# A change to a kernel

A Trainium2 kernel in Tile for eight cores. Each change is traced through the code before it is run; then its result is given, and at the end why.

## The inputs

From the reference program:

~~~python
D_MODEL = 2048
BATCH = 1
SEQ = 512
DEPTH = 1
CHUNK = 64
D_RNN = D_MODEL
LRU_HEADS = 8
LRU_BLOCK = D_RNN // LRU_HEADS
LRU_C = 8.0
CONV_W = 4
D_POOL = D_MODEL // 2
POOL_WINDOWS = (2, 4, 8, 16)
POOL_GROUPS = len(POOL_WINDOWS)
POOL_GW = D_POOL // POOL_GROUPS
N_BRANCH = 2
D_IN = 2 * D_RNN + D_POOL + N_BRANCH * D_MODEL
D_FF = 5632
FFN_CONV_W = 3
N_ADA = 6
EPS = 1e-6
kernel_name = "hybrid_rglru_pool_streaming_trunk"
_drawn_inputs = setup_float32
def setup_float32(seed: int = 0) -> dict:
    key = jax.random.key(0)
    ks = jax.random.split(key, 32)
    L, D = DEPTH, D_MODEL
    f32 = jnp.float32
    def nrm(k, shape, fan_in, mult=1.0):
        return jax.random.normal(k, shape, f32) * (mult * fan_in ** -0.5)
    def small(k, shape, s=0.02):
        return jax.random.normal(k, shape, f32) * s
    u = jax.random.uniform(ks[10], (L, D_RNN), f32, 0.9, 0.999)
    sig = u ** (1.0 / LRU_C)
    lam = jnp.log(sig) - jnp.log1p(-sig)
    return {
        "x": jax.random.normal(ks[0], (BATCH, SEQ, D), f32),
        "c": jax.random.normal(ks[1], (BATCH, D), f32),
        "ada_w": nrm(ks[2], (L, D, N_ADA * D), D, 0.5),
        "ada_b": small(ks[3], (L, N_ADA * D)),
        "norm_mix_g": 1.0 + small(ks[4], (L, D)),
        "w_in": nrm(ks[5], (L, D, D_IN), D),
        "b_in": small(ks[6], (L, D_IN)),
        "conv_w": nrm(ks[7], (L, CONV_W, D_RNN), CONV_W),
        "conv_b": small(ks[8], (L, D_RNN)),
        "lru_wa": nrm(ks[9], (L, LRU_HEADS, LRU_BLOCK, LRU_BLOCK), LRU_BLOCK),
        "lru_ba": small(ks[11], (L, D_RNN)),
        "lru_wx": nrm(ks[12], (L, LRU_HEADS, LRU_BLOCK, LRU_BLOCK), LRU_BLOCK),
        "lru_bx": small(ks[13], (L, D_RNN)),
        "lru_lambda": lam,
        "pool_w": nrm(ks[14], (L, POOL_GROUPS, POOL_GW, POOL_GW), POOL_GW),
        "pool_b": small(ks[15], (L, D_POOL)),
        "pool_scale": 1.0 + small(ks[16], (L, D_POOL), 0.1),
        "proj_a": nrm(ks[17], (L, D_RNN, D), D_RNN),
        "proj_b": nrm(ks[18], (L, D_POOL, D), D_POOL),
        "w_out": nrm(ks[19], (L, D, D), D),
        "norm_ffn_g": 1.0 + small(ks[20], (L, D)),
        "w_up": nrm(ks[21], (L, D, 2 * D_FF), D),
        "ffn_conv_w": nrm(ks[22], (L, FFN_CONV_W, 2 * D_FF), FFN_CONV_W),
        "ffn_conv_b": small(ks[23], (L, 2 * D_FF)),
        "w_down": nrm(ks[24], (L, D_FF, D), D_FF),
        "final_g": 1.0 + small(ks[25], (D,)),
    }
def setup_float32(seed=0):
    import zlib
    import numpy as np
    out = dict(_drawn_inputs(seed))
    spreads = {}
    factors = {'norm_mix_g': 8.0,
     'b_in': 4.934,
     'conv_b': 4.944,
     'lru_wa': 2.674,
     'lru_ba': 45.294,
     'lru_bx': 21.689,
     'pool_b': 22.136,
     'pool_scale': 3.803,
     'norm_ffn_g': 8.0,
     'ffn_conv_b': 8.0,
     'final_g': 2.718}
    for name, (base, spread) in spreads.items():
        noise = np.random.default_rng([zlib.crc32(name.encode()), seed]).standard_normal(out[name].shape)
        drawn = base * np.exp(spread * noise) if base else spread * noise
        out[name] = jnp.asarray(drawn.astype(out[name].dtype))
    for name, factor in factors.items():
        out[name] = (out[name] * factor).astype(out[name].dtype)
    return out
def setup_inputs():
    return {k: jnp.asarray(v).astype(jnp.bfloat16) for k, v in setup_float32(0).items()}
~~~

## The kernel

This version passes the check below.

~~~python
import numpy as np
import ml_dtypes
import concourse.bass as bass
import concourse.tile as tile
from concourse import mybir
AX = ("core_a", "core_b", "hbm")
ACT = mybir.ActivationFunctionType
ALU = mybir.AluOpType
BF = mybir.dt.bfloat16
F32 = mybir.dt.float32
GROUPS = [list(range(8))]
EPS = 1e-6
PE_ = mybir.EngineType.PE
POOL_ = mybir.EngineType.Pool
SP_ = mybir.EngineType.SP
ACT_ = mybir.EngineType.Activation
def input_shard_spec():
    return {
        "conv_w": (None, None, AX),
        "conv_b": (None, AX),
        "lru_wa": (None, AX, None, None),
        "lru_wx": (None, AX, None, None),
        "lru_ba": (None, AX),
        "lru_bx": (None, AX),
        "lru_lambda": (None, AX),
        "proj_a": (None, None, AX),
        "proj_b": (None, None, AX),
        "w_out": (None, None, AX),
        "norm_ffn_g": (None, AX),
        "pool_w": (None, ("core_a", "core_b"), None, "hbm"),
        "pool_b": (None, AX),
        "pool_scale": (None, AX),
        "w_down": (None, AX, None),
    }
def _tables():
    wins = [2, 4, 8, 16]
    pt = np.zeros((8, 128, 24), np.float32)
    for r in range(8):
        w = wins[r // 2]
        for l, lv in enumerate((1, 2, 4, 8)):
            pt[r, :, l] = 1.0 if w > lv else 0.0
        pt[r, :, 4] = 1.0 / w
        for t in range(16):
            pt[r, :, 8 + t] = w / min(t + 1, w)
    sel = np.zeros((128, 8, 128), np.float32)
    for R in range(8):
        for a in range(16):
            for cb in range(8):
                sel[R * 16 + a, cb, a * 8 + cb] = 1.0
    bo = np.zeros((128, 128), np.float32)
    for q in range(128):
        for s in range(128):
            bo[q, s] = 1.0 / 2048 if q // 8 == s // 8 else 0.0
    sel8 = np.zeros((8, 128), np.float32)
    for q in range(128):
        sel8[q % 8, q] = 1.0
    return pt, sel.reshape(128, 1024), bo, sel8
def kernel(tc, ins, outs):
    nc = tc.nc
    out = outs[0]
    pid = nc.partition_id()
    pt_np, sel_np, bo_np, sel8_np = _tables()
    bf = ml_dtypes.bfloat16
    d_pt = nc.inline_tensor(pt_np, name="pooltab")
    d_sel = nc.inline_tensor(sel_np.astype(bf), name="selbig")
    d_bo = nc.inline_tensor(bo_np, name="blockones")
    d_sel8 = nc.inline_tensor(sel8_np, name="sel8")
    d_id = nc.inline_tensor(np.eye(128, dtype=np.float32).astype(bf), name="ident")
    import contextlib
    es = contextlib.ExitStack()
    with es:
        cp = es.enter_context(tc.tile_pool(name="const", bufs=1))
        wp = es.enter_context(tc.tile_pool(name="wts", bufs=1))
        ap_ = es.enter_context(tc.tile_pool(name="acts", bufs=1))
        tp = es.enter_context(tc.tile_pool(name="tmp", bufs=2))
        wq = es.enter_context(tc.tile_pool(name="wq", bufs=9))
        pp = es.enter_context(tc.tile_pool(name="psum", bufs=8, space=bass.MemoryType.PSUM))
        def ps(dt=F32, w=512):
            return pp.tile([128, w], dt, tag="ps", name="ps")
        es.enter_context(tc.manual_schedule(engines={PE_, POOL_, SP_, ACT_}))
        xall = ap_.tile([128, 4, 2048], BF, name="xall", tag="R1")
        xn = [xall[:, t, :] for t in range(4)]
        c16 = cp.tile([16, 128], BF, name="c16")
        nc.sync.dma_start(out=c16[:], in_=ins["c"][0].rearrange("(r p) -> r p", p=128))
        nc.scalar.dma_start(out=xn[0], in_=ins["x"][0, 0:128, :])
        ident = cp.tile([128, 128], BF, name="ident")
        nc.sync.dma_start(out=ident[:], in_=d_id[:, :])
        nc.scalar.dma_start(out=xn[1], in_=ins["x"][0, 128:256, :])
        for t in (2, 3):
            nc.sync.dma_start(out=xn[t], in_=ins["x"][0, t * 128 : (t + 1) * 128, :])
        vg28 = cp.tile([28, 128], BF, name="vg28")
        nc.scalar.dma_start(out=vg28[0:16, :], in_=ins["norm_mix_g"][0].rearrange("(r p) -> r p", p=128))
        nc.scalar.dma_start(
            out=vg28[16:28, :],
            in_=ins["ada_b"][0].rearrange("(s c) -> s c", s=6)[:, bass.ds(pid * 256, 256)].rearrange("s (r p) -> s r p", p=128),
        )
        adav = ins["ada_w"][0].rearrange("(j p) (s c) -> p j s c", p=128, s=6)
        ada = {}
        def hold(dst, src):
            nc.vector.tensor_copy(dst, src)
        def ada_load(sg, split=1, gate=None, pool=None):
            t = (pool or wq).tile([128, 16, 256], BF, name=f"ada{sg}", tag="w8" if pool is None else "R0")
            q = 16 // split
            if gate is not None:
                hold(t[0:1, 0, 0:1], gate)
            for i in range(split):
                nc.sync.dma_start(
                    out=t[:, i * q : (i + 1) * q, :], in_=adav[:, i * q : (i + 1) * q, sg, bass.ds(pid * 256, 256)]
                )
            ada[sg] = t
        ada_load(1, 2)
        ada_load(0, 2)
        v2a = cp.tile([21, 128], BF, name="v2a")
        v2b = cp.tile([8, 128], BF, name="v2b")
        v3 = cp.tile([64, 128], BF, name="v3")
        nc.vector.memset(v3[:], 0.0)
        def rows(v2, eng, r0, n, src):
            eng.dma_start(out=v2[r0 : r0 + n, :], in_=src.rearrange("(r p) -> r p", p=128))
        b_in = ins["b_in"][0]
        nc.gpsimd.dma_start(out=v2a[0:8, :], in_=ins["conv_w"][0].rearrange("k (r p) -> (k r) p", p=128))
        rows(v2a, nc.gpsimd, 8, 2, ins["conv_b"][0])
        nc.gpsimd.dma_start(
            out=v2a[16:20, :],
            in_=b_in[0:4096].rearrange("(s c) -> s c", s=2)[:, bass.ds(pid * 256, 256)].rearrange("s (r p) -> s r p", p=128),
        )
        rows(v2a, nc.gpsimd, 20, 1, b_in[bass.ds(pid * 128 + 4096, 128)])
        rows(v2a, nc.gpsimd, 10, 2, ins["lru_ba"][0])
        rows(v2a, nc.gpsimd, 12, 2, ins["lru_bx"][0])
        rows(v2a, nc.gpsimd, 14, 2, ins["lru_lambda"][0])
        w_in = ins["w_in"][0].rearrange("(j p) c -> p j c", p=128)
        def wload(name, src, ncol, split=1, gate=None):
            t = wq.tile([128, 16, ncol], BF, name=name, tag="w8") if ncol == 256 else ap_.tile([128, 16, ncol], BF, name=name, tag="X")
            q = 16 // split
            for i in range(split):
                if gate is not None and i == split - 1:
                    hold(t[0:1, i * q, 0:1], gate)
                nc.sync.dma_start(out=t[:, i * q : (i + 1) * q, :], in_=src[:, i * q : (i + 1) * q, :])
            return t
        ones8 = cp.tile([8, 128], F32, name="ones8")
        nc.vector.memset(ones8[:], 1.0 / 2048)
        epst = cp.tile([128, 1], F32, name="epst")
        nc.vector.memset(epst[:], EPS)
        onesb = cp.tile([128, 1], BF, name="onesb")
        nc.vector.memset(onesb[:], 1.0)
        cact = cp.tile([16, 128], BF, name="cact")
        nc.scalar.activation(cact[:], c16[:], ACT.Silu)
        identf = cp.tile([128, 128], F32, name="identf")
        nc.vector.tensor_copy(identf[:], ident[:])
        pst = ps(BF)
        nc.tensor.transpose(pst[:, 0:16], cact[:], ident[0:16, 0:16])
        cT = cp.tile([128, 16], BF, name="cT")
        nc.vector.tensor_copy(cT[:], pst[:, 0:16])
        vg = cp.tile([128, 28], F32, name="vg")
        nc.tensor.transpose(pst[:, 16:44], vg28[:], ident[0:28, 0:28])
        nc.vector.tensor_copy(vg[:], pst[:, 16:44])
        hT = ap_.tile([128, 16, 512], BF, name="hT", tag="H")
        sst_ = []
        jnk = ap_.tile([128, 2, 2048], BF, name="jnk", tag="PT")
        def xnorm(t):
            junk = jnk[:, t % 2, :]
            ss = tp.tile([128, 1], F32, name="ssx", bufs=4)
            if t < 2:
                nc.vector.tensor_tensor_reduce(
                    out=junk, in0=xn[t], in1=xn[t], scale=1.0 / 2048, scalar=0.0, op0=ALU.mult, op1=ALU.add, accum_out=ss[:]
                )
            else:
                nc.scalar.activation(junk, xn[t], ACT.Square, scale=float(2048 ** -0.5), accum_out=ss[:])
            sst_.append(ss)
        def xnorm2(t):
            ss = sst_[t]
            rr = tp.tile([128, 1], F32, name="rrx")
            nc.scalar.activation(rr[:], ss[:], ACT.Sqrt, bias=epst[:])
            nc.vector.reciprocal(rr[:], rr[:])
            nc.vector.tensor_scalar(out=xn[t], in0=xn[t], scalar1=rr[:], scalar2=None, op0=ALU.mult)
        def xtrans(t):
            for q in range(4):
                p = ps(BF)
                for i in range(4):
                    j = q * 4 + i
                    nc.tensor.transpose(p[:, i * 128 : (i + 1) * 128], xn[t][:, j * 128 : (j + 1) * 128], ident[:])
                dst = hT[:, q * 4 : q * 4 + 4, t * 128 : (t + 1) * 128]
                src = p[:].rearrange("p (i f) -> p i f", i=4)
                if t >= 2 and q % 2:
                    nc.scalar.copy(dst, src)
                else:
                    nc.vector.tensor_copy(dst, src)
        xnorm(0)
        xnorm2(0)
        xnorm(1)
        xnorm2(1)
        xnorm(2)
        xnorm2(2)
        xnorm(3)
        xnorm2(3)
        xtrans(0)
        xtrans(1)
        def matvec(sg, dst):
            wt = ada[sg]
            p = [ps(), ps()]
            for j in range(16):
                for m in range(2):
                    nc.tensor.matmul(
                        p[m][:, 0:1], lhsT=wt[:, j, m * 128 : (m + 1) * 128], rhs=cT[:, j : j + 1],
                        start=(j == 0), stop=(j == 15),
                    )
            for m in range(2):
                nc.vector.tensor_add(dst[:, m : m + 1], p[m][:, 0:1], vg[:, 16 + 2 * sg + m : 17 + 2 * sg + m])
        modo = cp.tile([128, 6, 2], F32, name="modo")
        matvec(1, modo[:, 0, :])
        xtrans(2)
        matvec(0, modo[:, 1, :])
        xtrans(3)
        modall = ap_.tile([128, 8, 2, 2], F32, name="modall")
        with tc.collective(replica_groups=GROUPS, shared_outs=[modall[:]], sems=1) as cc:
            sm = cc.sems
            inc = cc.remote_dma_broadcast_einops(modall[:], modo[:, 0:2, :], remote_sem=sm[0], repeat="R p s m -> S p R s m")
            cc.wait_inc(sm[0], inc, acquire=[modall[:]])
        nc.gpsimd.dma_start(
            out=v2b[0:4, :],
            in_=b_in[5120:9216].rearrange("(s c) -> s c", s=2)[:, bass.ds(pid * 256, 256)].rearrange("s (r p) -> s r p", p=128),
        )
        rows(v2b, nc.gpsimd, 4, 2, ins["norm_ffn_g"][0])
        rows(v2b, nc.gpsimd, 6, 1, ins["pool_b"][0])
        rows(v2b, nc.gpsimd, 7, 1, ins["pool_scale"][0])
        pwo = wp.tile([128, 2, 128], BF, name="pwo")
        nc.gpsimd.dma_start(out=pwo[:], in_=ins["pool_w"][0, 0].rearrange("(j p) c -> p j c", p=128))
        xo = ap_.tile([128, 4, 256], BF, name="xo", tag="S0")
        nc.gpsimd.dma_start(
            out=xo[:], in_=ins["x"][0].rearrange("(t p) c -> p t c", p=128)[:, :, bass.ds(pid * 256, 256)]
        )
        fcw, fcb = ins["ffn_conv_w"][0], ins["ffn_conv_b"][0].rearrange("(k c) -> k c", k=1)
        for k0, src in ((0, fcw), (3, fcb)):
            nk = src.shape[0]
            for base, off in ((0, 0), (20, 5632)):
                nc.gpsimd.dma_start(
                    out=v3[base + k0 * 5 : base + (k0 + nk) * 5, :],
                    in_=src[:, bass.ds(pid * 704 + off, 640)].rearrange("k (r p) -> k r p", p=128),
                )
            nc.gpsimd.dma_start(
                out=v3[40 + k0 : 40 + k0 + nk, :].rearrange("k (h c) -> k h c", h=2),
                in_=src.rearrange("k (h c) -> k h c", h=2)[:, :, bass.ds(pid * 704 + 640, 64)],
            )
        selbig = cp.tile([128, 8, 128], BF, name="selbig")
        nc.gpsimd.dma_start(out=selbig[:], in_=d_sel[:, :].rearrange("p (c q) -> p c q", c=8))
        bo = cp.tile([128, 128], F32, name="bo")
        nc.gpsimd.dma_start(out=bo[:], in_=d_bo[:, :])
        sel8 = cp.tile([8, 128], F32, name="sel8")
        nc.gpsimd.dma_start(out=sel8[:], in_=d_sel8[:, :])
        fg8 = cp.tile([8, 256], BF, name="fg8")
        nc.gpsimd.dma_start(out=fg8[:], in_=ins["final_g"].rearrange("(r p) -> r p", p=256))
        w_xr = wload("w_xr", w_in[:, :, bass.ds(pid * 256, 256)], 256, split=2, gate=modo[0:1, 1, 0:1])
        wa = wp.tile([128, 2, 256], BF, name="wa")
        nc.sync.dma_start(out=wa[:], in_=ins["lru_wa"][0, 0].rearrange("(j p) c -> p j c", p=128))
        wx = wp.tile([128, 2, 256], BF, name="wx")
        nc.sync.dma_start(out=wx[:], in_=ins["lru_wx"][0, 0].rearrange("(j p) c -> p j c", p=128))
        pooltab = cp.tile([128, 24], F32, name="pooltab")
        nc.sync.dma_start(out=pooltab[:], in_=d_pt[bass.ds(pid, 1), :, :].rearrange("o p f -> (o p) f"))
        w_pl = wload("w_pl", w_in[:, :, bass.ds(pid * 128 + 4096, 128)], 128)
        w_g = wload("w_g", w_in[:, :, bass.ds(pid * 256 + 2048, 256)], 256)
        gs1 = cp.tile([128, 8, 2], F32, name="gs1")
        nc.vector.scalar_tensor_tensor(
            out=gs1[:], in0=modall[:, :, 0, :], scalar=1.0, in1=vg[:, 0:16].rearrange("p (r m) -> p r m", m=2),
            op0=ALU.add, op1=ALU.mult,
        )
        sh1 = modall[:, :, 1, :]
        for j in range(16):
            g1, b1 = gs1[:, j // 2, j % 2 : j % 2 + 1], sh1[:, j // 2, j % 2 : j % 2 + 1]
            if j in (9, 12, 15):
                nc.scalar.activation(hT[:, j, :], hT[:, j, :], ACT.Identity, bias=b1, scale=g1)
            else:
                nc.vector.tensor_scalar(out=hT[:, j, :], in0=hT[:, j, :], scalar1=g1, scalar2=b1, op0=ALU.mult, op1=ALU.add)
        def zt(wt, m):
            p = ps()
            for j in range(16):
                nc.tensor.matmul(
                    p[:], lhsT=wt[:, j, m * 128 : (m + 1) * 128], rhs=hT[:, j, :], start=(j == 0), stop=(j == 15)
                )
            return p
        pv = ps(BF)
        nc.tensor.transpose(pv[:, 0:21], v2a[:], ident[0:21, 0:21])
        va = cp.tile([128, 21], F32, name="va")
        nc.vector.tensor_copy(va[:], pv[:, 0:21])
        vb = cp.tile([128, 8], F32, name="vb")
        wuv = ins["w_up"][0].rearrange("(j p) c -> p j c", p=128)
        w_up = []
        def wup_load(i, gate=None):
            nj = 3 if i < 5 else 1
            t = wq.tile([128, 3, 1408], BF, name=f"w_up{i}", tag="w8")
            if gate is not None:
                hold(t[0:1, 0, 0:1], gate)
            for d0, s0, n in ((0, 0, 704), (768, 5632, 640), (704, 5632 + 640, 64)):
                nc.sync.dma_start(
                    out=t[:, 0:nj, d0 : d0 + n],
                    in_=wuv[:, i * 3 : i * 3 + nj, bass.ds(pid * 704 + s0, n)],
                )
            w_up.append(t)
        xrb = ap_.tile([128, 2, 512], BF, name="xrb", tag="S1")
        def xconv(m):
            p = zt(w_xr, m)
            xs = tp.tile([128, 515], F32, name="xs", tag="g2", bufs=10)
            nc.vector.memset(xs[:, 0:3], 0.0)
            nc.scalar.activation(xs[:, 3:515], p[:], ACT.Identity, bias=va[:, 16 + m : 17 + m])
            xr = tp.tile([128, 512], F32, name="xr", tag="g2", bufs=10)
            nc.vector.tensor_scalar(
                out=xr[:], in0=xs[:, 3:515], scalar1=va[:, 6 + m : 7 + m], scalar2=va[:, 8 + m : 9 + m],
                op0=ALU.mult, op1=ALU.add,
            )
            for k in (2, 1, 0):
                dst = xrb[:, m, :] if k == 0 else xr[:]
                nc.vector.scalar_tensor_tensor(
                    out=dst, in0=xs[:, k : k + 512], scalar=va[:, 2 * k + m : 1 + 2 * k + m], in1=xr[:],
                    op0=ALU.mult, op1=ALU.add,
                )
            return xs
        xs = xconv(0)
        w_ga = wload("w_ga", w_in[:, :, bass.ds(pid * 256 + 5120, 256)], 256, gate=xs[0:1, 3:4])
        xs = xconv(1)
        w_gb = wload("w_gb", w_in[:, :, bass.ds(pid * 256 + 7168, 256)], 256, gate=xs[0:1, 3:4])
        lam = va[:, 14:16]
        nl = cp.tile([128, 2], F32, name="nl")
        nl_a = cp.tile([128, 2], F32, name="nl_a")
        nc.scalar.activation(nl_a[:], lam, ACT.Abs)
        nc.scalar.activation(nl_a[:], nl_a[:], ACT.Exp, scale=-1.0)
        nc.vector.tensor_scalar_add(nl_a[:], nl_a[:], 1.0)
        nc.scalar.activation(nl_a[:], nl_a[:], ACT.Ln)
        nc.vector.tensor_scalar_min(nl[:], lam, 0.0)
        nc.vector.tensor_sub(nl[:], nl[:], nl_a[:])
        nl4 = cp.tile([128, 2], F32, name="nl4")
        nl8 = cp.tile([128, 2], F32, name="nl8")
        nln4 = cp.tile([128, 2], F32, name="nln4")
        nc.vector.tensor_scalar_mul(nl4[:], nl[:], 4.0)
        nc.vector.tensor_scalar_mul(nl8[:], nl[:], 8.0)
        nc.vector.tensor_scalar_mul(nln4[:], nl[:], -4.0)
        hb = cp.tile([128, 4], F32, name="hb")
        nc.vector.tensor_scalar_mul(hb[:], va[:, 10:14], 0.5)
        p = zt(w_pl, 0)
        xp = tp.tile([128, 528], F32, name="xp", tag="g2", bufs=10)
        xq = tp.tile([128, 528], F32, name="xq", tag="g2", bufs=10)
        x0 = tp.tile([128, 512], F32, name="x0", tag="g2", bufs=10)
        nc.vector.memset(xp[:, 0:16], 0.0)
        nc.vector.memset(xq[:, 0:16], 0.0)
        nc.scalar.activation(xp[:, 16:528], p[:], ACT.Identity, bias=va[:, 20:21])
        nc.scalar.activation(x0[:], p[:], ACT.Identity, bias=va[:, 20:21])
        ada_load(2, gate=x0[0:1, 0:1])
        a, b = xp, xq
        for l, lv in enumerate((1, 2, 4, 8)):
            nc.vector.scalar_tensor_tensor(
                out=b[:, 16:528], in0=a[:, 16 - lv : 528 - lv], scalar=pooltab[:, l : l + 1], in1=a[:, 16:528],
                op0=ALU.mult, op1=ALU.add,
            )
            a, b = b, a
        nc.vector.tensor_mul(a[:, 16:32], a[:, 16:32], pooltab[:, 8:24])
        pm = tp.tile([128, 512], BF, name="pm", tag="g2", bufs=10)
        nc.vector.scalar_tensor_tensor(
            out=pm[:], in0=a[:, 16:528], scalar=pooltab[:, 4:5], in1=x0[:], op0=ALU.mult, op1=ALU.subtract
        )
        ya_all = ap_.tile([128, 8, 2, 512], BF, name="ya_all", tag="R0")
        p_all = ap_.tile([128, 8, 512], BF, name="p_all", tag="PA")
        yb = ap_.tile([128, 8, 512], BF, name="yb", tag="X")
        with tc.collective(replica_groups=GROUPS, shared_outs=[ya_all[:], p_all[:], yb[:]], sems=3) as cc:
            sm = cc.sems
            inc = cc.remote_dma_broadcast_einops(p_all[:], pm[:], remote_sem=sm[1], repeat="R p t -> S p R t")
            cc.wait_inc(sm[1], inc, acquire=[p_all[:]])
            p2 = ap_.tile([128, 2, 512], BF, name="p2")
            lg = []
            for m in range(2):
                pr = ps()
                for k in range(2):
                    nc.tensor.matmul(pr[:], lhsT=wa[:, k, m * 128 : (m + 1) * 128], rhs=xrb[:, k, :], start=(k == 0), stop=(k == 1))
                pi = ps()
                for k in range(2):
                    nc.tensor.matmul(pi[:], lhsT=wx[:, k, m * 128 : (m + 1) * 128], rhs=xrb[:, k, :], start=(k == 0), stop=(k == 1))
                lg.append((pr, pi))
            hts = []
            lt = []
            for m in range(2):
                pr, pi = lg[m]
                rt = tp.tile([128, 512], F32, name="rt", tag="g2", bufs=10)
                it = tp.tile([128, 512], F32, name="it", tag="g2", bufs=10)
                nc.scalar.activation(rt[:], pr[:], ACT.Tanh, bias=hb[:, m : m + 1], scale=0.5)
                nc.scalar.activation(it[:], pi[:], ACT.Tanh, bias=hb[:, 2 + m : 3 + m], scale=0.5)
                if m == 0:
                    ada_load(4, gate=it[0:1, 0:1])
                    nc.sync.dma_start(out=p2[:], in_=p_all[:, bass.ds((pid // 2) * 2, 2), :])
                else:
                    w_pbt = wq.tile([128, 8, 256], BF, name="w_pb", tag="w8")
                    w_pb = w_pbt[:]
                    hold(w_pb[0:1, 0, 0:1], it[0:1, 0:1])
                    nc.sync.dma_start(out=w_pb, in_=ins["proj_b"][0].rearrange("(j p) c -> p j c", p=128))
                    w_pa = wload("w_pa", ins["proj_a"][0].rearrange("(j p) c -> p j c", p=128), 256)
                at = tp.tile([128, 512], F32, name="at", tag="g2", bufs=10)
                e2 = tp.tile([128, 512], F32, name="e2", tag="g2", bufs=10)
                nc.scalar.activation(at[:], rt[:], ACT.Exp, scale=nl4[:, m : m + 1], bias=nl4[:, m : m + 1])
                nc.scalar.activation(e2[:], rt[:], ACT.Exp, scale=nl8[:, m : m + 1], bias=nl8[:, m : m + 1])
                nc.scalar.activation(rt[:], rt[:], ACT.Tanh, scale=nln4[:, m : m + 1], bias=nln4[:, m : m + 1])
                nc.vector.scalar_tensor_tensor(out=e2[:], in0=e2[:], scalar=1.0, in1=rt[:], op0=ALU.add, op1=ALU.mult)
                nc.vector.scalar_tensor_tensor(out=it[:], in0=it[:], scalar=1.0, in1=xrb[:, m, :], op0=ALU.add, op1=ALU.mult)
                lt.append((at, e2, it))
            for at, e2, it in lt:
                nc.scalar.activation(e2[:], e2[:], ACT.Sqrt, scale=0.25)
                nc.vector.tensor_mul(it[:], it[:], e2[:])
                ht = tp.tile([128, 512], F32, name="ht", tag="g2", bufs=10)
                nc.vector.tensor_tensor_scan(out=ht[:], data0=at[:], data1=it[:], initial=0.0, op0=ALU.mult, op1=ALU.add)
                hts.append(ht)
            gl = ap_.tile([128, 2, 512], BF, name="gl", tag="S2")
            ya = ap_.tile([128, 2, 512], BF, name="ya", tag="S3")
            for m in range(2):
                p = zt(w_g, m)
                nc.scalar.activation(gl[:, m, :], p[:], ACT.Gelu_apprx_tanh, bias=va[:, 18 + m : 19 + m])
            for m in range(2):
                nc.vector.tensor_mul(ya[:, m, :], hts[m][:], gl[:, m, :])
            inc = cc.remote_dma_broadcast_einops(ya_all[:], ya[:], remote_sem=sm[0], repeat="R p m t -> S p R m t")
            cc.wait_inc(sm[0], inc, acquire=[ya_all[:]])
            pv = ps(BF)
            nc.tensor.transpose(pv[:, 0:8], v2b[:], ident[0:8, 0:8])
            nc.vector.tensor_copy(vb[:], pv[:, 0:8])
            hg = cp.tile([128, 4], F32, name="hg")
            nc.vector.tensor_scalar_mul(hg[:], vb[:, 0:4], 0.5)
            ga = ap_.tile([128, 2, 512], BF, name="ga")
            gb = ap_.tile([128, 2, 512], BF, name="gb")
            def gate(i, wt, gt):
                for m in range(2):
                    p = zt(wt, m)
                    nc.scalar.activation(gt[:, m, :], p[:], ACT.Tanh, bias=hg[:, 2 * i + m : 2 * i + m + 1], scale=0.5)
            xoT = ap_.tile([128, 2, 512], BF, name="xoT")
            for m in range(2):
                p = ps(BF)
                for t in range(4):
                    nc.tensor.transpose(p[:, t * 128 : (t + 1) * 128], xo[:, t, m * 128 : (m + 1) * 128], ident[:])
                nc.vector.tensor_copy(xoT[:, m, :], p[:])
            gate(0, w_ga, ga)
            w_o = wload("w_o", ins["w_out"][0].rearrange("(j p) c -> p j c", p=128), 256, gate=ga[0:1, 1, 0:1])
            ada_load(3)
            pbs = cp.tile([128, 1], F32, name="pbs")
            nc.vector.tensor_mul(pbs[:], vb[:, 6:7], vb[:, 7:8])
            p = ps()
            for k in range(2):
                nc.tensor.matmul(p[:], lhsT=pwo[:, k, :], rhs=p2[:, k, :], start=(k == 0), stop=(k == 1))
            ybo = tp.tile([128, 512], BF, name="ybo", tag="g2", bufs=10)
            nc.vector.tensor_scalar(out=ybo[:], in0=p[:], scalar1=vb[:, 7:8], scalar2=pbs[:], op0=ALU.mult, op1=ALU.add)
            inc = cc.remote_dma_broadcast_einops(yb[:], ybo[:], remote_sem=sm[2], repeat="R p t -> S p R t")
            cc.wait_inc(sm[2], inc, acquire=[yb[:]])
        mgA = ap_.tile([128, 2, 8, 2, 256], BF, name="mgA", tag="R1")
        mgh = [mgA[:, 0], mgA[:, 1]]
        x2A = ap_.tile([128, 8, 2, 288], BF, name="x2A", tag="PT")
        x2B = ap_.tile([128, 8, 2, 256], BF, name="x2B", tag="PA")
        x2h = [x2A[:, :, :, 0:256], x2B[:]]
        sst = ap_.tile([8, 2, 256], F32, name="sst", tag="S0")
        ssh = [sst[:, h, :] for h in range(2)]
        m_sh2 = ap_.tile([128, 8, 2], F32, name="m_sh2")
        m_gt2 = ap_.tile([128, 8, 2], F32, name="m_gt2")
        col3 = tc.collective(
            replica_groups=GROUPS,
            shared_outs=[mgA[:], x2h[0], x2B[:], ssh[0], ssh[1], m_sh2[:], m_gt2[:]],
            sems=8,
        )
        cc = col3.__enter__()
        sm = cc.sems
        gate(1, w_gb, gb)
        wup_load(0)
        matvec(2, modo[:, 2, :])
        matvec(4, modo[:, 3, :])
        mc = cp.tile([128, 2], F32, name="mc")
        nc.vector.tensor_scalar_mul(mc[:], modo[:, 2, :], 0.5)
        gs2 = cp.tile([128, 2], F32, name="gs2")
        nc.vector.scalar_tensor_tensor(
            out=gs2[:], in0=modo[:, 3, :], scalar=1.0, in1=vb[:, 4:6], op0=ALU.add, op1=ALU.mult
        )
        x2b = ap_.tile([128, 2, 512], BF, name="x2b", tag="S3")
        rbt = ap_.tile([128, 2, 256], F32, name="rbt", tag="S1")
        rbs = [rbt[:, h, :] for h in range(2)]
        def wd_load(i):
            t = wq.tile([128, 2, 2048], BF, name=f"w_d{i}", tag="w8")
            nc.sync.dma_start(
                out=t[:, 0, :] if i == 2 else t[:],
                in_=ins["w_down"][0, 512:640, :] if i == 2
                else ins["w_down"][0, i * 256 : (i + 1) * 256, :].rearrange("(j p) c -> p j c", p=128),
            )
            if i == 2:
                nc.sync.dma_start(out=t[0:64, 1, :], in_=ins["w_down"][0, 640:704, :])
            return t
        for h in range(2):
            mg = tp.tile([128, 2, 256], BF, name="mg", tag="g2", bufs=10)
            hs = slice(h * 256, (h + 1) * 256)
            for m in range(2):
                pb = ps()
                for j in range(8):
                    nc.tensor.matmul(pb[:, 0:256], lhsT=w_pb[:, j, m * 128 : (m + 1) * 128], rhs=yb[:, j, hs], start=(j == 0), stop=(j == 7))
                tb = tp.tile([128, 256], F32, name="tb", tag="g2", bufs=10)
                nc.vector.scalar_tensor_tensor(out=tb[:], in0=gb[:, m, hs], scalar=1.0, in1=pb[:, 0:256], op0=ALU.add, op1=ALU.mult)
                if m == 0 and h == 1:
                    wup_load(1, tb[0:1, 0:1])
                pa = ps()
                for j in range(16):
                    nc.tensor.matmul(
                        pa[:, 0:256], lhsT=w_pa[:, j, m * 128 : (m + 1) * 128], rhs=ya_all[:, j // 2, j % 2, hs],
                        start=(j == 0), stop=(j == 15),
                    )
                ta = tp.tile([128, 256], F32, name="ta", tag="g2", bufs=10)
                nc.vector.scalar_tensor_tensor(out=ta[:], in0=ga[:, m, hs], scalar=1.0, in1=pa[:, 0:256], op0=ALU.add, op1=ALU.mult)
                nc.vector.tensor_add(mg[:, m, :], ta[:], tb[:])
            inc = cc.remote_dma_broadcast_einops(mgh[h], mg[:], remote_sem=sm[h], repeat="R p m t -> S p R m t")
            cc.wait_inc(sm[h], inc, acquire=[mgh[h]])
            if h == 0:
                matvec(3, modo[:, 4, :])
                inc = cc.remote_dma_broadcast_einops(m_sh2[:], modo[:, 4, :], remote_sem=sm[6], repeat="R p f -> S p R f")
                cc.wait_inc(sm[6], inc, acquire=[m_sh2[:]])
                for c in range(2):
                    nc.vector.tensor_copy(x2A[:, :, :, 256 + c], m_sh2[:])
        def wout(h, mid=None):
            hs = slice(h * 256, (h + 1) * 256)
            x2g = tp.tile([128, 2, 256], BF, name="x2g", tag="g2", bufs=10)
            x2s = tp.tile([128, 2, 256], BF, name="x2s", tag="g2", bufs=10)
            for m in range(2):
                p = ps()
                for j in range(16):
                    nc.tensor.matmul(
                        p[:, 0:256], lhsT=w_o[:, j, m * 128 : (m + 1) * 128], rhs=mgh[h][:, j // 2, j % 2, :],
                        start=(j == 0), stop=(j == 15),
                    )
                nc.vector.scalar_tensor_tensor(
                    out=x2b[:, m, hs], in0=p[:, 0:256], scalar=mc[:, m : m + 1], in1=xoT[:, m, hs], op0=ALU.mult, op1=ALU.add
                )
                nc.vector.tensor_scalar(
                    out=x2g[:, m, :], in0=x2b[:, m, hs], scalar1=gs2[:, m : m + 1], scalar2=None, op0=ALU.mult
                )
                nc.scalar.activation(x2s[:, m, :], x2b[:, m, hs], ACT.Square)
                if m == 0 and mid is not None:
                    mid()
            inc = cc.remote_dma_broadcast_einops(x2h[h], x2g[:], remote_sem=sm[2 + h], repeat="R p m t -> S p R m t")
            cc.wait_inc(sm[2 + h], inc, acquire=[x2h[h]])
            return x2s
        def sumsq(h, x2s):
            p = ps()
            for m in range(2):
                nc.tensor.matmul(p[0:1, 0:256], lhsT=onesb[:], rhs=x2s[:, m, :], start=(m == 0), stop=(m == 1))
            ssr = tp.tile([1, 256], F32, name="ssr", tag="g2", bufs=10)
            nc.vector.tensor_copy(ssr[:], p[0:1, 0:256])
            if h == 0:
                wup_load(2, ssr[0:1, 0:1])
            else:
                wup_load(3, ssr[0:1, 0:1])
                wup_load(4)
                wup_load(5)
            inc2 = cc.remote_dma_broadcast_einops(ssh[h], ssr[:], remote_sem=sm[4 + h], repeat="R p f -> S (R p) f")
            cc.wait_inc(sm[4 + h], inc2, acquire=[ssh[h]])
        def rstd(h):
            p = ps()
            nc.tensor.matmul(p[:, 0:256], lhsT=ones8[:], rhs=ssh[h], start=True, stop=True)
            nc.scalar.activation(rbs[h], p[:, 0:256], ACT.Sqrt, bias=epst[:])
            nc.vector.reciprocal(rbs[h], rbs[h])
        xsA = wout(0)
        xsB = wout(1, lambda: sumsq(0, xsA))
        vf = cp.tile([128, 64], F32, name="vf")
        p = ps(BF)
        nc.tensor.transpose(p[:, 0:64], v3[:], ident[0:64, 0:64])
        nc.vector.tensor_copy(vf[:], p[:, 0:64])
        vw = cp.tile([128, 4, 11], F32, name="vw")
        nc.vector.tensor_copy(vw[:, :, 0:5], vf[:, 0:20].rearrange("p (k i) -> p k i", i=5))
        nc.vector.tensor_copy(vw[:, :, 5:10], vf[:, 20:40].rearrange("p (k i) -> p k i", i=5))
        nc.vector.tensor_copy(vw[:, :, 10], vf[:, 40:44])
        sumw = cp.tile([128, 11], F32, name="sumw")
        nc.vector.tensor_add(sumw[:], vw[:, 0, :], vw[:, 1, :])
        nc.vector.tensor_add(sumw[:], sumw[:], vw[:, 2, :])
        cbB = cp.tile([128, 11], F32, name="cbB")
        hal = cp.tile([128, 11, 2], F32, name="hal")
        u = ap_.tile([128, 6, 512], BF, name="u", tag="X")
        gt2b = cp.tile([128, 256], F32, name="gt2b")
        fgb = cp.tile([128, 256], F32, name="fgb")
        ov = out[0].rearrange("(t k) d -> t (k d)", t=4).rearrange("t (r q f) -> q t r f", r=8, q=128)
        def up_w(i, j):
            if i < 5:
                return w_up[j // 3][:, j % 3, i * 128 : (i + 1) * 128]
            if i < 10:
                return w_up[j // 3][:, j % 3, 768 + (i - 5) * 128 : 768 + (i - 4) * 128]
            return w_up[j // 3][:, j % 3, 640:768]
        def up_mm(p, i, h, j):
            n = 258 if h == 0 else 256
            xt = x2A if h == 0 else x2B
            nc.tensor.matmul(p[:, 0:n], lhsT=up_w(i, j), rhs=xt[:, j // 2, j % 2, 0:n], start=(j == 0), stop=(j == 15))
        def up_st(p, i, h):
            st = tp.tile([128, 258], F32, name="sup", tag="g2", bufs=10)
            if h == 0:
                nc.vector.tensor_scalar(out=st[:, 0:2], in0=p[:, 256:258], scalar1=-1.0, scalar2=None, op0=ALU.mult)
                nc.vector.scalar_tensor_tensor(
                    out=cbB[:, i : i + 1], in0=p[:, 256:257], scalar=sumw[:, i : i + 1], in1=vw[:, 3, i : i + 1],
                    op0=ALU.mult, op1=ALU.add,
                )
            else:
                nc.vector.tensor_copy(st[:, 0:2], hal[:, i, :])
            nc.vector.tensor_mul(st[:, 2:258], p[:, 0:256], rbs[h])
            if h == 0:
                nc.scalar.copy(hal[:, i, :], st[:, 256:258])
            return st
        def up_ev(p, i, h, st=None):
            if st is None:
                st = up_st(p, i, h)
            y = tp.tile([128, 256], F32, name="ycv", tag="g2", bufs=10)
            nc.scalar.activation(y[:], st[:, 2:258], ACT.Identity, bias=cbB[:, i : i + 1], scale=vw[:, 2, i : i + 1])
            for k in (1, 0):
                nc.vector.scalar_tensor_tensor(
                    out=y[:], in0=st[:, k : k + 256], scalar=vw[:, k, i : i + 1], in1=y[:], op0=ALU.mult, op1=ALU.add
                )
            return y
        def up(i, h):
            p = ps()
            for j in range(16):
                up_mm(p, i, h, j)
            return up_ev(p, i, h)
        def up_pair(i, h, pp2=None):
            hs = slice(h * 256, (h + 1) * 256)
            if pp2 is not None:
                y = up_ev(None, i, h, pp2[0])
            else:
                y = up(i, h) if i < 5 else up(10, h)
            sl = tp.tile([128, 256], F32, name="sl", tag="g2", bufs=10)
            if i < 5:
                nc.scalar.activation(sl[:], y[:], ACT.Silu)
                yl = up(5 + i, h) if pp2 is None else up_ev(None, 5 + i, h, pp2[1])
                nc.vector.tensor_mul(u[:, i, hs], sl[:], yl[:])
            else:
                nc.scalar.activation(sl[0:64, :], y[0:64, :], ACT.Silu)
                nc.vector.tensor_mul(u[0:64, 5, hs], sl[0:64, :], y[64:128, :])
        grp = [(ps(), ps()) for _ in range(3)]
        for j0 in range(0, 16, 3):
            if j0 == 3:
                sumsq(1, xsB)
            if j0 == 6:
                rstd(0)
            if j0 == 9:
                rstd(1)
            for i in range(3):
                for k in range(2):
                    for j in range(j0, min(j0 + 3, 16)):
                        up_mm(grp[i][k], i + 5 * k, 0, j)
        ada_load(5, pool=ap_, gate=rbs[1][0:1, 0:1])
        w_d = [wd_load(i) for i in range(3)]
        sts = [(up_st(grp[i][0], i, 0), up_st(grp[i][1], i + 5, 0)) for i in range(3)]
        for i in range(3):
            up_pair(i, 0, sts[i])
        up_pair(3, 0)
        x2n = ap_.tile([128, 4, 256], BF, name="x2n", tag="S2")
        for t2 in range(2):
            p = ps(BF)
            for t in (2 * t2, 2 * t2 + 1):
                for m in range(2):
                    c0 = (t % 2) * 256 + m * 128
                    nc.tensor.transpose(p[:, c0 : c0 + 128], x2b[:, m, t * 128 : (t + 1) * 128], ident[:])
            nc.scalar.copy(x2n[:, 2 * t2 : 2 * t2 + 2, :], p[:].rearrange("p (t c) -> p t c", t=2))
        up_pair(4, 0)
        up_pair(5, 0)
        matvec(5, modo[:, 5, :])
        inc = cc.remote_dma_broadcast_einops(m_gt2[:], modo[:, 5, :], remote_sem=sm[7], repeat="R p f -> S p R f")
        cc.wait_inc(sm[7], inc, acquire=[m_gt2[:]])
        col3.__exit__(None, None, None)
        x2r = ap_.tile([128, 4, 256], BF, name="x2r")
        rs_all = ap_.tile([128, 4, 2048], BF, name="rs_all", tag="R0")
        fin = ap_.tile([128, 4, 8, 256], BF, name="fin", tag="R1")
        with tc.collective(replica_groups=GROUPS, shared_outs=[x2r[:], rs_all[:], fin[:]], sems=16) as cc:
            sm = cc.sems
            parts = ap_.tile([128, 2, 2048], BF, name="parts", tag="PT")
            def down_mm(pn, t, n, i):
                kp = 128 if i < 5 else 64
                nc.tensor.matmul(
                    pn[:], lhsT=u[0:kp, i, t * 128 : (t + 1) * 128], rhs=w_d[i // 2][0:kp, i % 2, n * 512 : (n + 1) * 512],
                    start=(i == 0), stop=(i == 5),
                )
            def evac(part, n, pn):
                if n % 2:
                    nc.scalar.copy(part[:, n * 512 : (n + 1) * 512], pn[:])
                else:
                    nc.vector.tensor_copy(part[:, n * 512 : (n + 1) * 512], pn[:])
            def rs_send(part, t, c0, c1, sem):
                inc = cc.remote_dma_broadcast_einops(
                    rs_all[:, t, c0:c1], part[:, c0:c1], remote_sem=sem, rearrange="R (S a) f -> S (R a) f"
                )
                cc.wait_inc(sem, inc, acquire=[rs_all[:, t, c0:c1]])
            def down(t):
                pn = [ps() for _ in range(4)]
                for i in range(6):
                    for n in range(4):
                        down_mm(pn[n], t, n, i)
                part = parts[:, t % 2, :]
                for n in range(4):
                    evac(part, n, pn[n])
                rs_send(part, t, 0, 2048, sm[1 + t])
            def rsum(t, cbs, p):
                for cb in cbs:
                    nc.tensor.matmul(
                        p[:, 0:256], lhsT=selbig[:, cb, :], rhs=rs_all[:, t, cb * 256 : (cb + 1) * 256],
                        start=(cb == 0), stop=(cb == 7),
                    )
            def fnorm1(t, p):
                y = tp.tile([128, 256], F32, name="yfin", tag="g2", bufs=10)
                nc.vector.tensor_mul(y[:], p[:, 0:256], gt2b[:])
                nc.vector.tensor_add(y[:], y[:], x2r[:, t, :])
                jk = tp.tile([128, 256], F32, name="jk", tag="g2", bufs=10)
                ss = tp.tile([128, 1], F32, name="ssf")
                nc.scalar.activation(jk[:], y[:], ACT.Square, accum_out=ss[:])
                return y, ss
            def fnorm2(t, y, ss):
                p2 = ps()
                nc.tensor.matmul(p2[:, 0:1], lhsT=bo[:], rhs=ss[:], start=True, stop=True)
                rr = tp.tile([128, 1], F32, name="rrf")
                nc.scalar.activation(rr[:], p2[:, 0:1], ACT.Sqrt, bias=epst[:])
                nc.vector.reciprocal(rr[:], rr[:])
                yo = tp.tile([128, 256], BF, name="yo", tag="g2", bufs=10)
                nc.vector.scalar_tensor_tensor(out=yo[:], in0=y[:], scalar=rr[:], in1=fgb[:], op0=ALU.mult, op1=ALU.mult)
                inc = cc.remote_dma_broadcast_einops(fin[:, t, :, :], yo[:], remote_sem=sm[9 + t], repeat="R q f -> S q R f")
                cc.wait_inc(sm[9 + t], inc, acquire=[fin[:, t, :, :]])
                nc.sync.dma_start(out=ov[:, t], in_=fin[:, t])
            inc = cc.remote_dma_broadcast_einops(x2r[:], x2n[:], remote_sem=sm[0], rearrange="R (S a) t f -> S (a R) t f")
            cc.wait_inc(sm[0], inc, acquire=[x2r[:]])
            gtr = cp.tile([8, 256], F32, name="gtr")
            fg8f = tp.tile([8, 256], F32, name="fg8f", tag="g2", bufs=10)
            nc.vector.tensor_copy(fg8f[:], fg8[:])
            up_pair(0, 1)
            p = ps()
            for m in range(2):
                nc.tensor.transpose(p[0:8, m * 128 : (m + 1) * 128], m_gt2[:, :, m], identf[:])
            nc.vector.tensor_copy(gtr[:], p[0:8, 0:256])
            up_pair(1, 1)
            down(0)
            down(1)
            p = ps()
            nc.tensor.matmul(p[:, 0:256], lhsT=sel8[:], rhs=gtr[:], start=True, stop=True)
            nc.tensor.matmul(p[:, 256:512], lhsT=sel8[:], rhs=fg8f[:], start=True, stop=True)
            nc.vector.tensor_copy(gt2b[:], p[:, 0:256])
            nc.vector.tensor_copy(fgb[:], p[:, 256:512])
            up_pair(2, 1)
            p = ps()
            rsum(0, range(8), p)
            f0 = fnorm1(0, p)
            up_pair(3, 1)
            fnorm2(0, *f0)
            p = ps()
            rsum(1, range(8), p)
            f1 = fnorm1(1, p)
            up_pair(4, 1)
            fnorm2(1, *f1)
            up_pair(5, 1)
            dum = cp.tile([128, 1], F32, name="dum")
            nc.scalar.activation(dum[:], epst[:], ACT.Sqrt)
            down(2)
            part = parts[:, 1, :]
            for n in range(4):
                if n < 3:
                    pn = ps()
                    for i in range(6):
                        down_mm(pn, 3, n, i)
                    (nc.scalar.copy if n == 1 else nc.vector.tensor_copy)(part[:, n * 512 : (n + 1) * 512], pn[:])
                    rs_send(part, 3, n * 512, (n + 1) * 512, sm[4 + n])
                else:
                    for q in range(2):
                        pn = ps()
                        c0 = 1536 + q * 256
                        for i in range(6):
                            kp = 128 if i < 5 else 64
                            nc.tensor.matmul(
                                pn[:, 0:256], lhsT=u[0:kp, i, 384:512], rhs=w_d[i // 2][0:kp, i % 2, c0 : c0 + 256],
                                start=(i == 0), stop=(i == 5),
                            )
                        (nc.vector.tensor_copy if q else nc.scalar.copy)(part[:, c0 : c0 + 256], pn[:, 0:256])
                        rs_send(part, 3, c0, c0 + 256, sm[7 + q])
                if n == 1:
                    p = ps()
                    rsum(2, range(8), p)
                    f2 = fnorm1(2, p)
                if n == 2:
                    fnorm2(2, *f2)
            p = ps()
            rsum(3, range(8), p)
            f3 = fnorm1(3, p)
            fnorm2(3, *f3)
~~~

## The check

Each version is built for the chip and then run in the instruction-level simulator with its race detector on. The run must end, and the outputs must be finite and agree with the reference within bounds. A version can fail by a data race, a semaphore race, a deadlock, NaN or inf, wrong values, a read of memory that it has not written, or a refusal by the build. The simulator fills memory that was never written with NaN and refuses most reads of bytes that still belong to an earlier tile. Tile gives a tile its slot at its first write; tiles of one tag take their slots in the order in which the code first writes them, while other ready work may be reordered; a deadlock over slots is found when the kernel is built. The race detector takes semaphore waits and drains, with what follows from them, as order. Queue order serves between TensorE's matmuls and transposes, except in the row-tile case below; on another engine it does not order a compute instruction's write after an earlier compute instruction's read, whatever the distance. It also counts as data races, when nothing orders them, two engines on one PSUM bank and 32-partition quadrant, reads included; two matmuls from different row tiles of one tiling mode into one bank and quadrant; and two Pool instructions in which different Q7 cores both read or both write the same 16 partitions, the cores being counted from each operand's start partition. A wait on an engine's compute instruction covers its earlier compute instructions. Most reads of SBUF or PSUM bytes last written under another tensor's name are refused, padding included.

## Change 1, to the kernel above

~~~diff
--- before.py
+++ after.py
@@ -654,11 +654,12 @@
         cc.wait_inc(sm[7], inc, acquire=[m_gt2[:]])
         col3.__exit__(None, None, None)
         x2r = ap_.tile([128, 4, 256], BF, name="x2r")
-        rs_all = ap_.tile([128, 4, 2048], BF, name="rs_all", tag="R0")
+        rs_all = ap_.tile([128, 4, 256], BF, name="rs_all", tag="PT")
+        flg = ap_.tile([8, 4, 8], BF, name="flg")
+        parts = ap_.tile([128, 4, 2048], BF, name="parts", tag="R0")
         fin = ap_.tile([128, 4, 8, 256], BF, name="fin", tag="R1")
-        with tc.collective(replica_groups=GROUPS, shared_outs=[x2r[:], rs_all[:], fin[:]], sems=16) as cc:
+        with tc.collective(replica_groups=GROUPS, shared_outs=[x2r[:], rs_all[:], fin[:], flg[:]], shared_ins=[parts[:]], sems=16) as cc:
             sm = cc.sems
-            parts = ap_.tile([128, 2, 2048], BF, name="parts", tag="PT")
             def down_mm(pn, t, n, i):
                 kp = 128 if i < 5 else 64
                 nc.tensor.matmul(
@@ -670,29 +671,27 @@
                     nc.scalar.copy(part[:, n * 512 : (n + 1) * 512], pn[:])
                 else:
                     nc.vector.tensor_copy(part[:, n * 512 : (n + 1) * 512], pn[:])
-            def rs_send(part, t, c0, c1, sem):
+            def rs_send(part, t, sem):
                 inc = cc.remote_dma_broadcast_einops(
-                    rs_all[:, t, c0:c1], part[:, c0:c1], remote_sem=sem, rearrange="R (S a) f -> S (R a) f"
-                )
-                cc.wait_inc(sem, inc, acquire=[rs_all[:, t, c0:c1]])
+                    flg[:, t, :], part[0:1, :].rearrange("p (n f) -> p n f", n=8)[:, :, 0], remote_sem=sm[(5, 13, 14, 15)[t]], repeat="R p f -> S (R p) f"
+                )
+                cc.wait_inc(sm[(5, 13, 14, 15)[t]], inc, acquire=[flg[:, t, :], part])
+                inc = cc.remote_dma_broadcast_einops(
+                    rs_all[:, t, :], part, remote_sem=sem, reduce="R (S a) (c f) -> S (a c) f", op=ALU.add, sizes={"c": 8},
+                )
+                cc.wait_inc(sem, inc, acquire=[rs_all[:, t, :]], acquire_for_writing=[part])
             def down(t):
                 pn = [ps() for _ in range(4)]
                 for i in range(6):
                     for n in range(4):
                         down_mm(pn[n], t, n, i)
-                part = parts[:, t % 2, :]
+                part = parts[:, t, :]
                 for n in range(4):
                     evac(part, n, pn[n])
-                rs_send(part, t, 0, 2048, sm[1 + t])
-            def rsum(t, cbs, p):
-                for cb in cbs:
-                    nc.tensor.matmul(
-                        p[:, 0:256], lhsT=selbig[:, cb, :], rhs=rs_all[:, t, cb * 256 : (cb + 1) * 256],
-                        start=(cb == 0), stop=(cb == 7),
-                    )
-            def fnorm1(t, p):
+                rs_send(part, t, sm[1 + t])
+            def fnorm1(t):
                 y = tp.tile([128, 256], F32, name="yfin", tag="g2", bufs=10)
-                nc.vector.tensor_mul(y[:], p[:, 0:256], gt2b[:])
+                nc.vector.tensor_mul(y[:], rs_all[:, t, :], gt2b[:])
                 nc.vector.tensor_add(y[:], y[:], x2r[:, t, :])
                 jk = tp.tile([128, 256], F32, name="jk", tag="g2", bufs=10)
                 ss = tp.tile([128, 1], F32, name="ssf")
@@ -728,28 +727,23 @@
             nc.vector.tensor_copy(gt2b[:], p[:, 0:256])
             nc.vector.tensor_copy(fgb[:], p[:, 256:512])
             up_pair(2, 1)
-            p = ps()
-            rsum(0, range(8), p)
-            f0 = fnorm1(0, p)
+            f0 = fnorm1(0)
             up_pair(3, 1)
             fnorm2(0, *f0)
-            p = ps()
-            rsum(1, range(8), p)
-            f1 = fnorm1(1, p)
+            f1 = fnorm1(1)
             up_pair(4, 1)
             fnorm2(1, *f1)
             up_pair(5, 1)
             dum = cp.tile([128, 1], F32, name="dum")
             nc.scalar.activation(dum[:], epst[:], ACT.Sqrt)
             down(2)
-            part = parts[:, 1, :]
+            part = parts[:, 3, :]
             for n in range(4):
                 if n < 3:
                     pn = ps()
                     for i in range(6):
                         down_mm(pn, 3, n, i)
                     (nc.scalar.copy if n == 1 else nc.vector.tensor_copy)(part[:, n * 512 : (n + 1) * 512], pn[:])
-                    rs_send(part, 3, n * 512, (n + 1) * 512, sm[4 + n])
                 else:
                     for q in range(2):
                         pn = ps()
@@ -761,14 +755,10 @@
                                 start=(i == 0), stop=(i == 5),
                             )
                         (nc.vector.tensor_copy if q else nc.scalar.copy)(part[:, c0 : c0 + 256], pn[:, 0:256])
-                        rs_send(part, 3, c0, c0 + 256, sm[7 + q])
                 if n == 1:
-                    p = ps()
-                    rsum(2, range(8), p)
-                    f2 = fnorm1(2, p)
+                    f2 = fnorm1(2)
                 if n == 2:
                     fnorm2(2, *f2)
-            p = ps()
-            rsum(3, range(8), p)
-            f3 = fnorm1(3, p)
+            rs_send(part, 3, sm[4])
+            f3 = fnorm1(3)
             fnorm2(3, *f3)
~~~

### Trace

**Step 1. Hunks in order.**
- Hunk 1: `rs_all` shrinks to `[128, 4, 256]` and moves from tag R0 to PT. `parts` grows to `[128, 4, 2048]`, moves from PT to R0, is created before the collective and is listed in `shared_ins`. A new `flg` `[8, 4, 8]` joins `shared_outs`.
- Hunk 2: `rs_send` becomes a flag broadcast on `sm[(5, 13, 14, 15)[t]]` followed by an adding DMA on `sem`. `down` uses `parts[:, t, :]`. `rsum` goes. `fnorm1` reads `rs_all[:, t, :]`.
- Hunk 3: the three printed `p = ps()` / `rsum` pairs there and at n == 1 go, and the last quarter uses `parts[:, 3, :]`.
- Hunk 4: five partial sends for t = 3 become one `rs_send(part, 3, sm[4])` after the loop.

**Step 2. Tag PT.** The first writes in order are `jnk`, `x2A`, `rs_all`. Sizes are 8192, 9216 and 4·256·2 = 2048 bytes, so the slot stays 9216. Could a peer or a local DMA write `rs_all` while `x2A` is still read? `x2A` is read by `up_mm` with h = 0, last in `up_pair(5, 0)`. That line comes before `col3.__exit__`, and the new collective opens after it. PE has a written order through `manual_schedule`. The reader is therefore earlier in program order, and the release that Tile generates depends on all accessors.

**Step 3. Tag R0.** The order is `ya_all` (16384 bytes), `ada5` (8192), `parts` (4·2048·2 = 16384). The slot does not grow. `ada5` is read last by `matvec(5, modo[:, 5, :])`, before `col3` exits, and `ya_all` is read last by the `pa` matmuls. The first data written to `parts` comes from the evacuations in `down(0)`. No waiting cycle appears: `matvec(5)` precedes `down(0)` on PE and does not need `parts`.

**Step 4. Space.** The growth is `flg`, 64 bytes a partition before padding. Const is about 11 KB, wts 2.5 KB, acts about 93.5 KB, tmp about 21.4 KB, wq 9·8448 = 76032 bytes. That is about 204 KB against roughly 213 KB usable, so a padded `flg` fits.

**Step 5. Semaphores.** `x2r` uses 0. The adding DMAs use `sm[1 + t]` = 1, 2, 3 for t = 0..2 and 4 for t = 3. Flags use 5, 13, 14, 15. `fin` uses 9 + t = 9..12. Indices 6, 7, 8 fall idle. All thirteen in use are distinct and below `sems=16`, and each serves one transfer, so no wait can be met by another transfer's increments.

**Step 6. Does the flag mean the whole part is ready?** The flag source is `part[0:1, :]` as eight groups of 256, element 0 of each: columns 0, 256, 512, ..., 1792. For `down(t)` the evacuations cover 0–511, 512–1023, 1024–1535, 1536–2047, so each contributes two flag columns. For t = 3 the last quarter has two writers, 1536–1791 and 1792–2047, and columns 1536 and 1792 name one each. Every writer covers partition 0 and all 128 partitions, so a dependency on partition 0 waits for the whole instruction. VectorE and ScalarE writers are both included.

**Step 7. Does the reader wait for all eight cores?** `repeat="R p f -> S (R p) f"` with a source of `[1, 8]` fills `flg[:, t, :]`, shape `[8, 8]`, one row per sender. `ssh[h]` has the same form with `[1, 256]`. The wait lists `acquire=[flg[:, t, :], part]`, so the adding DMA that names `part` follows all the flags. A peer's part is thus complete before it is read. Nothing reads `flg` as data.

**Step 8. Can a part be overwritten while peers read it?** The old code alternated two slots. Now t = 0, 1, 2, 3 have separate 2048-column slots, each written once; the final block uses `parts[:, 3, :]`. No second writer exists, and `acquire_for_writing=[part]` sits on the closing wait.

**Step 9. Layout.** Old: `sel[R * 16 + a, cb, a * 8 + cb] = 1.0` placed column block cb of source row S·16 + a at partition a·8 + cb, summed over R. New: `"R (S a) (c f) -> S (a c) f"` with c = 8 has a = 16 and f = 256. Core 3, a = 2, c = 5 reads row 50, columns 1280–1535, and lands in partition 21. The old partition was 2·8 + 5 = 21. `x2r`, `gt2b`, `fgb` and `ov` keep that order.

**Step 10. Legality of the new DMA.** Source and destination are both SBUF and bf16, so no cast arises. The Trainium skill assigns accumulation during DMA to GpSimd's software path; the line that picks the queue is not printed. The destination is 128 partitions in dim 0, and c is a free split on the source side. Would the sum start from unwritten `rs_all`, giving NaN? `reduce` names R only on the input and the result is one write of the whole tile; the call's expansion is not printed, so no initial read can be charged to it. The same holds for how `shared_ins` treats a tile not yet written at entry.

**Step 11. Precision and operands.** The eight bf16 parts were summed in fp32 PSUM; the sum now lands in bf16. One rounding is about 2^-9 relative, comparable with the rounding of each part and of the bf16 output. `tensor_mul(y, rs_all, gt2b)` is a VectorE op with two SBUF inputs at partition 0, bf16 and fp32 in, fp32 out.

**Step 12. Removed blocks and waiting.** Four `rsum` groups took their PSUM tiles and the `rs_all` wait with them; `fnorm1` now carries that wait. Fewer `ps` requests cannot lengthen a chain on eight slots. The `g2` sequence is unchanged: yfin, jk, then yo. For t = 3, evacuations need PSUM only, and `fnorm2(2, *f2)` needs reduce 2, sent before by every core. All cores issue in one identical order, and each awaited transfer is issued before what waits for it, so no cross-core cycle forms.

**Step 13. Weighing.** No printed line gives a fault. The riskiest new access is the remote read of `parts`; it is closed by `acquire=[flg[:, t, :], part]` over flags that sample every evacuation. What remains open is the builder's treatment of `shared_ins` and of the bf16 sum. The forecast is a pass, with a refusal or NaN as the lesser possibilities.

Verdict before the run: it passes the check (chance of passing: 66 in 100).

### Result

The version passed the check.

## Why change 1 passed

A near version failed with a data race:

~~~text
concourse.bass_interp.WorkerRaceCondition: Worker process crashed during simulation: 1 (exit code 1), 2 (exit code 1), 3 (exit code 1), 6 (exit code 1), 7 (exit code 1), 8 (exit code 1)
Worker 1 raised bass_rust.RaceCondition: Multi-core race on parts_1517: prior op issued by core 0, current op issued by core 5 (detected on core 0)
READ(parts_1517) without proper synchronization with prior op WRITE(parts_1517) which is core 0 DVE instruction #227, but this READ is only synchronized with core 0 DVE instructions through #182.
[cut]
~~~

From that version to this one:

~~~diff
--- before.py
+++ after.py
@@ -656,7 +656,8 @@
         x2r = ap_.tile([128, 4, 256], BF, name="x2r")
         rs_all = ap_.tile([128, 4, 256], BF, name="rs_all", tag="PT")
+        flg = ap_.tile([8, 4, 8], BF, name="flg")
         parts = ap_.tile([128, 4, 2048], BF, name="parts", tag="R0")
         fin = ap_.tile([128, 4, 8, 256], BF, name="fin", tag="R1")
-        with tc.collective(replica_groups=GROUPS, shared_outs=[x2r[:], rs_all[:], fin[:]], shared_ins=[parts[:]], sems=16) as cc:
+        with tc.collective(replica_groups=GROUPS, shared_outs=[x2r[:], rs_all[:], fin[:], flg[:]], shared_ins=[parts[:]], sems=16) as cc:
             sm = cc.sems
             def down_mm(pn, t, n, i):
@@ -672,4 +673,8 @@
                     nc.vector.tensor_copy(part[:, n * 512 : (n + 1) * 512], pn[:])
             def rs_send(part, t, sem):
+                inc = cc.remote_dma_broadcast_einops(
+                    flg[:, t, :], part[0:1, :].rearrange("p (n f) -> p n f", n=8)[:, :, 0], remote_sem=sm[(5, 13, 14, 15)[t]], repeat="R p f -> S (R p) f"
+                )
+                cc.wait_inc(sm[(5, 13, 14, 15)[t]], inc, acquire=[flg[:, t, :], part])
                 inc = cc.remote_dma_broadcast_einops(
                     rs_all[:, t, :], part, remote_sem=sem, reduce="R (S a) (c f) -> S (a c) f", op=ALU.add, sizes={"c": 8},
~~~

The most exposed place is the adding transfer in `rs_send`. By the settled facts of the tools, `reduce=` is a read: each core pulls its slice from all eight cores' `part`. Its own dependencies cover only its own evacuations, so a peer's `part` may still be unwritten.

The near version lacked the flags and showed exactly this: "Multi-core race on parts_1517", core 5 reading, "prior op" core 0's DVE instruction #227, synchronized only through #182. #227 writes `parts` on VectorE, and only the `tensor_copy` evacuations do that, so it is one of them; the print does not name its line.

Here each core first pushes `part[0:1, :]` at columns 0, 256, ..., 1792 into the peers' `flg`. That push reads part of what every evacuation wrote, so it follows all of them, on VectorE and ScalarE. Eight senders add 2 each, 16 in all. `acquire=[flg[:, t, :], part]` makes this core's later access to `part`, the pull, wait for that count. `acquire=[flg[:, t, :]]` alone would not name the buffer that the pull uses. That a pull is a read is a fact of the tools; that an unordered read fails is the check's rule and the message's.

Rewriting while peers read cannot arise: each t has its own quarter of `parts`, written once.

On a chip. No chip run of this version is shown, and a pass in the simulator leaves that open.

The trace in hindsight. The forecast was right. Steps 6 and 7 decided it: the eight sampled columns meet every evacuation, and the acquire names `part`.

Step 1 is false in its sorting. "Hunk 4: five partial sends" is wrong: the `sm[4 + n]` line, three trips, leaves in hunk 3, and hunk 4 drops only the two `sm[7 + q]` trips. Its "three printed `p = ps()` / `rsum` pairs there and at n == 1" counts two and one rightly, but the n == 1 pair leaves in hunk 4; the fourth pair, with `rsum(3, range(8), p)`, leaves there too and is left out until step 12 counts four.

Step 10's "one write of the whole tile" is also false: each call writes `rs_all[:, t, :]`, a quarter of the tile.

Steps 10 and 11 rested on lines not printed: the expansion of the adding transfer, `shared_ins`, and "One rounding". The pass settles in the simulator that the build accepts it, that no NaN arises and that the sum is within bounds. How many roundings occur stays unshown.

To carry over. When a push between cores becomes a `reduce=` pull, check that each core learns that every peer's source is fully written before it pulls; here that comes from a flag that depends on every writer, with a wait whose `acquire` names the buffer the pull uses.
